# A change to a kernel

A Trainium2 kernel in raw Bass. Each change is traced through the code before it is run; then its result is given, and at the end why.

## The inputs

From the reference program:

~~~python
D_MODEL = 2048
BATCH = 1
SEQ = 256
DEPTH = 1
CHUNK = 64
Q_BLOCK = 128
HEAD_DIM = 64
N_HEADS_DIFF = D_MODEL // (4 * HEAD_DIM)
N_HEADS_SB = D_MODEL // (4 * HEAD_DIM)
N_HEADS_CH = D_MODEL // (4 * HEAD_DIM)
DIFF_WIDTH = N_HEADS_DIFF * 2 * HEAD_DIM
SB_WIDTH = N_HEADS_SB * HEAD_DIM
CH_WIDTH = N_HEADS_CH * HEAD_DIM
MIX_WIDTH = DIFF_WIDTH + SB_WIDTH + CH_WIDTH
QKV_WIDTH = 3 * MIX_WIDTH
LEFT_CHUNKS = 8
BAND = (LEFT_CHUNKS + 1) * CHUNK
MAX_REL = 128
N_REL = (CHUNK - 1) + MAX_REL + 1
D_FF = 5632
CONV_WIDTH = 3
NORM_EPS = 1e-6
SUBLN_EPS = 1e-5
ROPE_THETA = 500000.0
N_MEM = 256
EPS = 1e-6
MLA_HEADS = 8
MLA_NOPE = 128
MLA_ROPE = 64
MLA_V = 128
MLA_Q_LORA = 512
MLA_KV_LORA = 256
DSA_HEADS = 8
DSA_HEAD_DIM = 128
DSA_ROT = DSA_HEAD_DIM // 4
IDX_HEADS = 16
IDX_DIM = 64
IDX_ROT = IDX_DIM // 4
TOPK_MAX = 256
X_HEADS = 4
X_HEAD_DIM = 128
D_FF_2 = 4 * D_MODEL
MIX_WIDTH_2 = MLA_HEADS * MLA_V + DSA_HEADS * DSA_HEAD_DIM
D_IN = int(sum(IN_SPLITS))
def setup_inputs(seed=0):
    out = dict(first_inputs(seed))
    for name, value in second_inputs(seed + 1).items():
        if name != "x":
            out[name + "_2"] = value
    return out
def setup_inputs(seed=0):
    import zlib
    import numpy as np
    out = dict(_drawn_inputs(seed))
    spreads = {}
    factors = {'lambda_q2': 8.0,
     'conv_b': 3.6,
     'g_mix_2': 2.753,
     'g_cq_2': 8.0,
     'g_ckv_2': 8.0,
     'g_cross_2': 8.0,
     'g_mem_2': 8.0,
     'g_mlp_2': 9.619,
     'g_final_2': 7.873}
    for name, (base, spread) in spreads.items():
        noise = np.random.default_rng([zlib.crc32(name.encode()), seed]).standard_normal(out[name].shape)
        drawn = base * np.exp(spread * noise) if base else spread * noise
        out[name] = jnp.asarray(drawn.astype(out[name].dtype))
    for name, factor in factors.items():
        out[name] = (out[name] * factor).astype(out[name].dtype)
    return out
~~~

## The kernel

This version passes the check below. Parts that the changes do not touch are left out, as marked.

~~~python
from contextlib import ExitStack
import numpy as np
import concourse.bass as bass
from concourse import mybir
F32 = mybir.dt.float32
F32R = mybir.dt.float32r
I32 = mybir.dt.int32
ALU = mybir.AluOpType
ACT = mybir.ActivationFunctionType
AX_X = mybir.AxisListType.X
P = 128
TOK = 256
TT = TOK // P
D = 2048
DK = D // P
CHUNK = 64
# ... lines 17 to 19 left out
NH = 8
MIX = 2048
N_REL = 192
IDX_HEADS = 16
TOPK = 64
NEG = -1.0e30
TAKEN = -3.0e38
PHASE = 16
TURNED_COLS = 256
# ... lines 29 to 35 left out
EXPS = "natural_log_exp_and_others"
# ... lines 37 to 77 left out
        self.stage, self.source, self.kind, self.part = stage, source, kind, part
        self.kts, self.k0, self.first, self.width, self.fresh = kts, k0, first, width, fresh
# ... lines 80 to 86 left out
    def add(stage, source, kind, parts, kts, k0=0, width=STRAIGHT_COLS):
# ... lines 88 to 140 left out
ROPED0 = {"k_idx": 0, "k_r": 12, "q_idx": 24, "q_r": 36, "q_d": 48, "k_d": 60}
HEADS_NORMED = {"diff": 3, "sb": 5, "band": 7}
def build_program(nc, dram, out_dram):
# ... lines 144 to 162 left out
        elif g.stage in ADDING:
# ... lines 164 to 171 left out
    with ctx:
        def sbuf(name, shape, dt=F32, scope=ctx):
# ... lines 174 to 182 left out
        consts = sbuf("consts", [P, n_const])
        gains = sbuf("gains", [P, n_gain])
# ... lines 185 to 192 left out
        rel = sbuf("rel", [P, NH, TOK], F32, scope)
# ... lines 194 to 218 left out
        staging = sbuf("staging", [P, TT, 1024], F32, scope)
# ... lines 220 to 249 left out
        mT = sbuf("mT", [P, DK, 2, TOK], F32R, scope)
        memT = sbuf("memT", [P, DK, TOK], F32, scope)
# ... lines 252 to 254 left out
        mem = sbuf("mem", [P, TT, D], F32, scope)
# ... lines 256 to 262 left out
        token_rows = {"attn": row_attn, "ffn": row_ffn, "mem": row_mem, "cross": row_cross, "mlp": row_mlp}
        x_turned = y1[:, :, :].rearrange("p t d -> p (t d)").rearrange("p (k c) -> p k c", k=DK)
# ... lines 265 to 267 left out
        def const(name):
            a, b = const_at[name]
            return consts[:, a:b]
        def gain(name, k):
            a = gain_at[name][0]
            return gains[:, a + k:a + k + 1]
        def unit_source(u):
            g = groups[group_of[u]]
            k = u - g.first + (g.k0 // 2 if g.kind == "straight" else 0)
            return dram[g.source][g.part, k].rearrange("p k c -> p (k c)")
        unit_cols = [unit_source(u).shape[1] for u in range(n_units)]
# ... lines 279 to 289 left out
        def token_stat(col):
            return stats[:, col:col + 1]
# ... lines 292 to 297 left out
        def straight_in(stage):
# ... lines 299 to 301 left out
            both = {"q_rope": cT, "v_mla": cT[:, 4:6], "vx": mT, "out_early": mixedT}.get(stage, xT)
# ... lines 303 to 318 left out
        def copied_out(stage, part, t):
            if stage == "tail":
                return tail[:, t, :]
            dst, first = {"v": (v1, 0), "c_q": (c_q, 8), "q_idx": (staging, 0), "q_rope": (q_rope, 0),
                          "v_mla": (v_m, 0), "q_d": (staging, 2), "k_d": (staging, 4), "v_d": (v_d, 6),
# ... lines 324 to 326 left out
        def copied_scale(stage, t):
            if stage == "v":
                return token_stat(t)
            if stage in ("tail", "c_q", "q_idx", "q_d", "k_d", "v_d"):
                return token_stat(TT + t)
            return token_stat(2 + t) if stage == "vx" else 1.0
        def junk_of(stage, part, t):
            if stage in ("attn", "o_late"):
                return (v1 if stage == "attn" else y1)[:, t, part * 512:(part + 1) * 512]
            if stage == "out_late":
                return (a3_pT if t else a3_p)[:, part]
            if stage == "ox":
                return mem[:, t, part * 512:(part + 1) * 512]
# ... lines 340 to 360 left out
        def head_mask(family, t):
            m0 = token_tile(t)[1]
            return const("blocked")[:, m0:m0 + token_tile(t)[0]] if family == "mla" else index_of[t]
# ... lines 364 to 370 left out
        def tensor_program(e):
            done = [0]
            def input_landed(g, u):
                kt = g.k0 + (u - g.first + 1) * g.per - 1
                if g.stage.startswith("down1"):
                    e.wait_ge(s["act_lo1_done"], kt // 2 + 1)
                elif g.stage.startswith("down2"):
                    e.wait_ge(s["act_lo2_done"], kt // 2 + 1)
                else:
                    if g.stage == "qk":
                        e.wait_ge(s["x_lo"], kt + 1)
                    if g.stage == "kx":
# ... lines 383 to 389 stand in the diff
                        e.wait_ge(s["turned_lo"], 2 * (TURNED0[burst] + kt // 2 + 1))
            def product(u, c):
                g, out = groups[group_of[u]], group_banks(group_of[u])[c]
                cols, slot = unit_cols[u], u % SPLIT_SLOTS
                w_hi, w_lo = hi_w[:, slot, 0:cols], lo_w[:, slot, 0:cols]
# ... lines 395 to 400 stand in the diff
                    e.matmul(out[:, 0:g.width], in_hi[:, at, rows], w_lo[:, cols_k], start=False, stop=False)
                    last = e.matmul(out[:, 0:g.width], in_lo[:, at, rows], w_hi[:, cols_k],
                                    start=False, stop=(kt == g.kts - 1))
# ... lines 404 to 406 left out
            def high_products(u):
# ... lines 408 to 410 left out
                for c in range(2):
                    for k in range(g.per):
                        kt, at = (u - g.first) * g.per + k, k * TURNED_COLS + c * P
                        last = e.matmul(pair[c][:, :], hi_w[:, slot, at:at + P],
                                        both[:, kt].rearrange("p h t -> p (h t)"), start=(kt == 0),
                                        stop=(kt == g.kts - 1), skip_group_check=True)
                    if low_first(u):
                        last.then_inc(s["w_used"], 1)
            def low_products(u):
# ... lines 420 to 422 left out
                for c in range(2):
                    for k in range(g.per):
                        kt, at = (u - g.first) * g.per + k, k * TURNED_COLS + c * P
                        last = e.matmul(pair[c][:, 0:TOK], lo_w[:, slot, at:at + P], both[:, kt, 0, :],
                                        start=False, stop=(kt == g.kts - 1), skip_group_check=True)
# ... lines 428 to 436 left out
            def units(n):
                for u in range(done[0], done[0] + n):
                    g = groups[group_of[u]]
                    if g.kind != "turned":
                        e.wait_ge(s["w_lo"], u + 1)
                    if u == g.first and group_of[u] >= 2:
                        name, count = bank_out[group_of[u] - 2]
                        e.wait_ge(s[name], count)
                    if g.fresh:
                        input_landed(g, u)
                    if g.kind == "turned":
                        turned_products(u)
                        continue
                    for c in range(2):
                        product(u, c)
                done[0] += n
# ... lines 453 to 459 left out
            def turn(burst, src, first, n):
                for pair in range(first, first + n):
# ... lines 462 to 465 left out
                    for k in range(2):
                        for t in range(TT):
                            kt = 2 * pair + k
                            last = e.transpose(bank[:, k * TOK + t * P:k * TOK + (t + 1) * P],
                                               src[:, t, kt * P:(kt + 1) * P], const("ident"))
                    last.then_inc(s["turned_pe"], 1)
            def turn_x(burst, piece):
                if burst == "mix":
                    e.wait_ge(s["x_gained"], 2 * (piece + 1))
                else:
                    e.wait_ge(s["x_added"], add_count[{"ffn": "o_late", "cross": "out_late", "mlp": "ox"}[burst], piece])
                turn(burst, x, 2 * piece, 2)
            def spread_row(name, pairs):
# ... lines 479 to 481 left out
                e.matmul(banks[4][:, 0:TOK], const("ones"), token_rows[name][:, :],
                         start=True, stop=True).then_inc(s["row_spread"], 1)
            def turn_tiles(burst, src, tiles):
                for pair in range((tiles + 1) // 2):
# ... lines 486 to 488 left out
                    for tile in range(2 * pair, min(2 * pair + 2, tiles)):
                        for t in range(TT):
                            j = tile - 2 * pair
                            last = e.transpose(banks[4 + p % 4][:, j * TOK + t * P:j * TOK + (t + 1) * P],
                                               src[:, t, tile * P:(tile + 1) * P], const("ident"))
# ... lines 494 to 506 left out
            def diff_turn(i):
# ... lines 508 to 512 left out
                for k in range(W // P):
                    last = e.transpose(banks[6][:, k * P:(k + 1) * P], p[:, k * P:(k + 1) * P], const("ident"))
# ... lines 515 to 526 left out
            def sb_scores(tile):
                e.wait_ge(s["rowed"], max(row_count["qk", 20 + tile], row_count["qk", 16 + tile]))
                if tile == 0:
                    e.wait_ge(s["diff_maxed"], 4 * NH)
                else:
                    e.wait_ge(s["sb_lin"], 6 * tile - 1)
                for half in range(2):
                    rows, bank = slice(64 * half, 64 * half + 64), banks[4 + half]
# ... lines 535 to 538 left out
            def sb_suffix(h):
# ... lines 540 to 543 left out
                else:
                    e.wait_ge(s["diff_pT"], 2 * NH)
                e.matmul(bank[:, 0:TOK], const("after"), l[:, 0:TOK], start=True, stop=True, skip_group_check=True)
                e.matmul(bank[:, P:TOK], const("ones"), l[:, TOK:SBW], start=False, stop=True, skip_group_check=True)
                e.matmul(bank[:, TOK:SBW], const("after"), l[:, TOK:SBW], start=False, stop=True,
                         skip_group_check=True).then_inc(s["sb_suffixed"], 1)
            def sb_values(h):
# ... lines 551 to 554 left out
                else:
                    e.wait_ge(s["copied"], copy_count["v", 2])
                    e.wait_ge(s["diff_valued"], 4 * NH)
# ... lines 558 to 561 left out
            def band_scores(tile):
# ... lines 563 to 567 left out
                for half in range(2):
                    rows = slice(64 * half, 64 * half + 64)
                    for t in range(TT):
                        e.matmul(banks[4 + half][:, key_cols(t)], qkT[rows, 24 + tile, t * P:(t + 1) * P],
                                 qkT[rows, 28 + tile, 0:token_tile(t)[0]], start=True, stop=True,
                                 skip_group_check=True).then_inc(s["band_scored"], 1)
            def band_turn(i):
# ... lines 575 to 578 left out
                for k in range(W // P):
                    last = e.transpose(banks[6][:, k * P:(k + 1) * P], p[:, k * P:(k + 1) * P], const("ident"))
# ... lines 581 to 601 left out
            def idx_scores(h):
# ... lines 603 to 606 left out
                for t in range(TT):
                    for half in range(2):
                        rows = slice(64 * half, 64 * half + 64)
                        last = e.matmul(banks[4 + (h + half) % 4][:, key_cols(t)],
# ... lines 611 to 614 left out
            def mla_scores(tile):
# ... lines 616 to 620 left out
                for half in range(2):
                    for t in range(TT):
                        tokens, h = slice(t * P, (t + 1) * P), 2 * tile + half
                        e.matmul(banks[4 + half][:, key_cols(t)], q_nT[:, h, tokens], k_nT[:, h, 0:token_tile(t)[0]],
                                 start=(t == 0), stop=False, skip_group_check=True)
                for half in range(2):
                    rows = slice(64 * half, 64 * half + 64)
                    for t in range(TT):
                        tokens = slice(t * P, (t + 1) * P)
                        last = e.matmul(banks[4 + half][:, key_cols(t)], q_rT[rows, tile, tokens],
# ... lines 631 to 652 left out
            def head_turn(family, h):
# ... lines 654 to 659 left out
                tiles = (0, 2, 1, 3) if family == "cross" else (0, 1, 2)
                for at, tile in enumerate(tiles):
                    last = e.transpose(banks[6][:, at * P:(at + 1) * P], p[:, tile * P:(tile + 1) * P], const("ident"))
# ... lines 663 to 717 left out
            for step in range(NH + 3):
                if step >= 3:
                    sb_values(step - 3)
                if 2 <= step < NH + 2:
                    sb_suffix(step - 2)
                units((2, 2, 3, 3, 2, 3, 2, 3, 2, 3, 3)[step])
                if step < NH and step % 2 == 0:
                    sb_scores(step // 2)
            units(1)
            e.wait_ge(s["sb_valued"], 3 * NH)
# ... lines 728 to 736 left out
            turn("y1", y1, 6, 2)
            units(1 + 3)
            for piece in range(3):
# ... lines 740 to 748 stand in the diff
            e.wait_ge(s["row_copied"], 2)
            for piece in range(3):
# ... lines 751 to 764 left out
            e.wait_ge(s["tiled"], TILED0["q_idx"])
# ... lines 766 to 771 left out
            e.wait_ge(s["roped"], ROPED0["q_idx"] + 12)
            turn_tiles("q_idx", staging, 8)
            for h in range(0, IDX_HEADS, 2):
# ... lines 775 to 778 left out
            e.wait_ge(s["roped"], ROPED0["q_r"] + 12)
            e.wait_ge(s["idx_relued"], IDX_HEADS)
            turn_tiles("q_r", q_rope, 4)
            units(8 + 5 + 3)
            e.wait_ge(s["roped"], ROPED0["q_d"] + 12)
            turn_tiles("q_d", staging, 8)
            attend("mla", MLA_FILL)
            units(1)
            e.wait_ge(s["mla_lo"], 8)
            e.wait_ge(s["roped"], ROPED0["k_d"] + 12)
            turn_tiles("k_d", staging, 8)
# ... lines 790 to 792 left out
            e.wait_ge(s["dsa_lo"], 8)
# ... lines 794 to 802 left out
            spread_row("mem", TURNED0["mlp"])
# ... lines 804 to 822 left out
            units(2)
            for piece in range(3):
# ... lines 825 to 833 stand in the diff
        def scalar_program(e):
            done = [0]
# ... lines 836 to 844 left out
            def square_sum(src, col, junk):
# ... lines 846 to 848 left out
                e.activation(junk, src, ACT.Square, accum_out=token_stat(col)).then_inc(s["x_squared"], 1)
# ... lines 850 to 889 left out
            def straight_group(g, n):
                for t in range(TT):
# ... lines 892 to 895 left out
                    if g.stage not in ADDING:
                        out = copied_out(g.stage, g.part, t)
                        e.wait_ge(s["w_used"], 2 * g.last + 1 + t)
                        if g.stage == "q_d":
                            e.wait_ge(s["tiled_pe"], TILED0["q_idx"] + 4)
# ... lines 901 to 906 left out
                        if g.stage == "vx":
                            e.wait_ge(s["root_post"], 4 * (ROOT["mem"] + 1))
                        e.activation(out, group_banks(n)[t][:, 0:g.width], ACT.Copy,
                                     scale=copied_scale(g.stage, t)).then_inc(s["copied"], 1)
                    elif g.stage in ("o_late", "out_late", "ox"):
# ... lines 912 to 921 left out
            def units(n):
                for u in range(done[0], done[0] + n):
                    split_hi(u + SPLIT_SLOTS - 1)
                    if u in out_at:
                        g = groups[out_at[u]]
                        (turned_group if g.kind == "turned" else straight_group)(g, out_at[u])
                done[0] += n
# ... lines 929 to 931 left out
            def turn_hi(burst, gain_name, dst, first, n, dst0=0):
                for pair in range(first, first + n):
                    p = TURNED0[burst] + pair
                    e.wait_ge(s["turned_pe"], p + 1)
                    for k in range(2):
                        kt = 2 * pair + k
                        scale = gain(gain_name, kt) if gain_name else 1.0
                        e.activation(dst[:, dst0 + kt, 0, :], banks[4 + p % 4][:, k * TOK:(k + 1) * TOK], ACT.Copy,
# ... lines 940 to 942 left out
            def rms_squares(name, src, dst, col):
                for t in range(TT):
                    e.activation(dst[:, t, :], src[:, t, :], ACT.Square,
                                 accum_out=token_stat(col + t)).then_inc(s["rms_squared"], 1)
            def turn_tiles(burst, tiles, dst, scale=1.0):
                for pair in range((tiles + 1) // 2):
                    p, w = TILED0[burst] + pair, min(2, tiles - 2 * pair)
# ... lines 950 to 953 left out
            def fine_exp(quarters, rest, out, event):
                e.activation(out, quarters, ACT.Exp, bias=const("eighth"), scale=0.25).then_inc(s[event], 1)
                e.activation(rest, rest, ACT.Exp, bias=const("less_eighth"),
                             scale=0.25).then_inc(s[event], 1)
            def diff_values(i):
# ... lines 959 to 963 left out
                e.activation(banks[7][:, TOK:TOK + P], banks[7][:, 0:P], ACT.Square, scale=scale,
                             accum_out=head_ss(0, t, h)).then_inc(s["diff_valued"], 1)
# ... lines 966 to 975 left out
            def diff_dist(h):
                if h >= 2:
                    e.wait_ge(s["diff_maxed"], 4 * (h - 1))
                e.activation(scaled_dist[:, h % 2, :], const("dist"), ACT.Copy,
                             scale=4 * 2.0 ** -(h + 1)).then_inc(s["diff_dist"], 1)
            def sb_values(h):
# ... lines 982 to 985 left out
                for t in range(TT):
                    e.activation(banks[7][:, TOK + t * HD:TOK + (t + 1) * HD], banks[7][:, t * HD:(t + 1) * HD],
                                 ACT.Square, accum_out=head_ss(1, t, h)).then_inc(s["sb_valued"], 1)
            def sb_ln(h):
                l = a1_s[:, h % 3, 0:SBW]
                if h == 0:
                    e.wait_ge(s["diff_combined"], 10 * NH)
# ... lines 993 to 999 left out
                e.activation(l, l, ACT.Ln, bias=const("one")).then_inc(s["sb_ln"], 1)
# ... lines 1001 to 1004 left out
            def band_valued(i):
# ... lines 1006 to 1009 left out
                e.activation(banks[7][:, TOK:TOK + HD], banks[7][:, 0:HD], ACT.Square, scale=scale,
                             accum_out=head_ss(2, t, h)).then_inc(s["band_valued"], 1)
# ... lines 1012 to 1031 left out
            def head_exp(family, h):
# ... lines 1033 to 1035 left out
                for t in range(TT):
                    keys = head_rows(family, t)
                    e.wait_ge(s[f"{family}_soft"], h + 1 if family == "cross" else 2 * h + t + 1)
                    if family == "cross":
                        e.activation(p[:, keys], banks[4 + h % 2][:, keys], ACT.Exp, bias=small[:, t:t + 1],
                                     accum_out=small[:, 2 + t:3 + t]).then_inc(s["cross_exped"], 1)
                    else:
                        e.activation(p[:, keys], sc[:, keys], ACT.Exp, bias=small[:, t:t + 1], scale=-1.0,
                                     accum_out=small[:, 2 + t:3 + t]).then_inc(s[f"{family}_exped"], 1)
# ... lines 1045 to 1066 left out
            def turned_hi(dst, src, gain_name, piece):
                for kt in range(4 * piece, 4 * piece + 4):
                    e.activation(dst[:, kt, 0, :], src[:, kt, :], ACT.Copy,
                                 scale=gain(gain_name, kt)).then_inc(s["x_hi" if gain_name == "attn" else "mem_hi"], 1)
            def x_hi(piece):
                e.wait_ge(s[f"xT_landed{piece}"], 16)
                turned_hi(xT, x_turned, "attn", piece)
            def x_squares(t):
# ... lines 1075 to 1082 stand in the diff
            split_hi(0)
            x_hi(1)
            split_hi(1)
# ... lines 1086 to 1088 left out
            units(2)
            x_squares(0)
            units(2)
# ... lines 1092 to 1103 stand in the diff
                if 3 <= step < 19:
                    diff_turn(step - 3)
                if 2 <= step < 18:
# ... lines 1107 to 1112 left out
            e.preload_act_table_set(EXPS)
            for step in range(NH + 3):
                if step >= 3:
                    sb_values(step - 3)
                if 1 <= step < NH + 1:
                    sb_ln(step - 1)
                if 2 <= step < NH + 2:
# ... lines 1120 to 1129 left out
            e.preload_act_table_set(EXPS)
# ... lines 1131 to 1134 left out
            units(3)
            e.wait_ge(s["w_used"], 2 * (last_unit["o_early"] + 1))
            for piece in range(3):
# ... lines 1138 to 1147 stand in the diff
            units(6)
            e.wait_ge(s["w_used"], 2 * (last_unit["down1_1"] + 1))
            for piece in range(3):
# ... lines 1151 to 1162 left out
            rms_squares("ckv", c_kv, low_kv, 4)
# ... lines 1164 to 1170 left out
            rms_squares("cq", c_q, low_q, 6)
            root("cq", stats[:, 6:6 + TT], TT)
            units(3)
            turn_hi("cq", "cq", cT, 0, 2)
# ... lines 1175 to 1182 stand in the diff
                e.activation(idx_buffer(h), banks[4 + h % 4][:, 0:3 * P], ACT.Relu,
                             scale=64 ** -0.5).then_inc(s["idx_relued"], 1)
            units(1 + 3)
# ... lines 1186 to 1188 left out
            e.preload_act_table_set(EXPS)
# ... lines 1190 to 1196 left out
            e.preload_act_table_set(ROOTS)
            e.wait_ge(s["w_used"], 2 * (last_unit["out_early"] + 1))
            e.wait_ge(s["memT_landed"], 16)
            for piece in range(4):
                turned_hi(mT, memT, "mem", piece)
                units(1)
# ... lines 1203 to 1211 stand in the diff
            units(2)
            turn_x("cross", 3)
            root("cross", stats[:, 0:TT], TT)
            units(2 + 8 + 3)
            e.preload_act_table_set(EXPS)
# ... lines 1217 to 1231 left out
            e.preload_act_table_set(ROOTS)
            units(2)
            for piece in range(3):
# ... lines 1235 to 1244 stand in the diff
            units(n_units - done[0])
            for t in range(TT):
                square_of(groups[-1], t)
                e.wait_ge(s["x_squared"], squares[0])
                e.wait_ge(s["root_pre"], ROOT_PRE[ROOT[f"final{t}"]])
                e.activation(token_stat(64), token_stat(SUMS + 4 * t + 3), ACT.Sqrt, bias=token_stat(141),
# ... lines 1251 to 1254 left out
                e.activation(x[:, t, cols], x[:, t, cols], ACT.Copy,
                             scale=token_stat(t)).then_inc(s["final_scaled"], 1)
            e.wait_ge(s["final_scaled"], TT)
            e.dma_start(out_dram[P:TOK, 1024:], x[:, 1, 1024:]).then_inc(s["stored"], 16)
        def vector_program(e):
# ... lines 1260 to 1322 left out
            def add_straight(g, n, t):
# ... lines 1324 to 1328 left out
                if g.stage == "out_early":
# ... lines 1330 to 1340 left out
            def units(n):
                for u in range(done[0], done[0] + n):
                    split_lo(u + SPLIT_SLOTS - 1)
                    if u in out_at:
                        g = groups[out_at[u]]
                        (turned_group if g.kind == "turned" else straight_group)(g, out_at[u])
                done[0] += n
# ... lines 1348 to 1350 left out
            def mean_plus_eps(view, n, eps):
                root_step(e.tensor_scalar(view, view, 1.0 / n, eps, ALU.mult, ALU.add))
# ... lines 1353 to 1359 left out
                e.scalar_tensor_tensor(t, r, -0.5, v, ALU.mult, ALU.mult).then_inc(s["root_post"], 1)
                e.wait_ge(s["root_post"], 4 * n + 2)
                e.tensor_tensor(t, t, r, ALU.mult).then_inc(s["root_post"], 1)
                e.wait_ge(s["root_post"], 4 * n + 3)
                e.scalar_tensor_tensor(v, t, 1.5, r, ALU.add, ALU.mult).then_inc(s["root_post"], 1)
# ... lines 1365 to 1382 left out
            def final_rest(t):
                col, rest, rest_mean, less_half = SUMS + 4 * t, token_stat(140), token_stat(141), token_stat(142)
# ... lines 1385 to 1392 left out
            def final_scales(t):
                col, r, step, less_half, n = SUMS + 4 * t, token_stat(64), token_stat(128), token_stat(142), FINAL_POST + 4 * t
                e.wait_ge(s["x_squared"], SQUARED0["final0"] + 7 + t)
                e.wait_ge(s["root_pre"], roots[0])
                e.tensor_scalar(step, token_stat(col + 3), -0.5 / D, less_half, ALU.mult,
# ... lines 1398 to 1401 left out
                e.scalar_tensor_tensor(step, step, r, r, ALU.mult, ALU.mult).then_inc(s["root_post"], 1)
                e.wait_ge(s["root_post"], n + 3)
                e.scalar_tensor_tensor(token_stat(t), step, 1.5, r, ALU.add, ALU.mult).then_inc(s["root_post"], 1)
                e.wait_ge(s["root_post"], n + 4)
            def diagonal_row(name, col):
                scale = stats[:, col:col + TT].unsqueeze(2).to_broadcast([P, TT, P])
                e.tensor_tensor(token_rows[name][:, :].rearrange("p (t k) -> p t k", t=TT),
                                const("ident").unsqueeze(1).to_broadcast([P, TT, P]), scale,
# ... lines 1410 to 1413 left out
            def turn_lo(burst, gain_name, dst, first, n, dst0=0):
                for pair in range(first, first + n):
                    p = TURNED0[burst] + pair
                    e.wait_ge(s["turned_hi"], 2 * (p + 1))
                    for k in range(2):
                        kt = 2 * pair + k
                        scale = gain(gain_name, kt) if gain_name else 1.0
                        e.scalar_tensor_tensor(dst[:, dst0 + kt, 1, :], banks[4 + p % 4][:, k * TOK:(k + 1) * TOK],
# ... lines 1422 to 1425 left out
            def turned_lo(dst, src, gain_name, piece):
                hi, lo = ("x_hi", "x_lo") if gain_name == "attn" else ("mem_hi", "mem_lo")
                for kt in range(4 * piece, 4 * piece + 4):
                    e.wait_ge(s[hi], kt + 1)
                    e.scalar_tensor_tensor(dst[:, kt, 1, :], src[:, kt, :], gain(gain_name, kt),
                                           dst[:, kt, 0, :].bitcast(F32), ALU.mult, ALU.subtract).then_inc(s[lo], 1)
            def x_lo(piece):
                turned_lo(xT, x_turned, "attn", piece)
            def rms_scales(name, n, col):
                e.wait_ge(s["rms_squared"], RMS0[name] + TT)
                mean_plus_eps(stats[:, col:col + TT], n, 1e-6)
                root(name, stats[:, col:col + TT], TT)
            def rms_scaled(name, src, dst, n, col):
                rms_scales(name, n, col)
                for t in range(TT):
                    e.tensor_scalar(dst[:, t, :], src[:, t, :], token_stat(col + t), None,
                                    ALU.mult).then_inc(s["rms_normed"], 1)
            def head_norm(name, branch, c0, w, eps):
# ... lines 1444 to 1449 left out
                for t in range(TT):
                    view = y1[:, t, c0:c0 + 8 * w].rearrange("p (h c) -> p h c", c=w)
                    scale = ss1[:, 16 * branch + 8 * t:16 * branch + 8 * t + 8].unsqueeze(2).to_broadcast([P, 8, w])
                    e.tensor_tensor(view, view, scale, ALU.mult).then_inc(s["head_normed"], 1)
# ... lines 1454 to 1493 left out
            def sb_softplus(h):
# ... lines 1495 to 1500 left out
                else:
                    e.wait_ge(s["diff_turned"], 2 * NH)
# ... lines 1503 to 1505 left out
                e.tensor_tensor(diagonal, diagonal, const("causal").unsqueeze(1).to_broadcast([P, 2, P]),
# ... lines 1507 to 1516 left out
            def sb_weights(h):
# ... lines 1518 to 1522 left out
                e.tensor_tensor(diagonal, diagonal, const("causal").unsqueeze(1).to_broadcast([P, 2, P]),
                                ALU.mult).then_inc(s["sb_w"], 1)
            def band_soft(i):
# ... lines 1526 to 1533 left out
                if i == 0:
                    e.wait_ge(s["rel_masked"], NH)
                    e.wait_ge(s["sb_valued"], 3 * NH)
# ... lines 1537 to 1539 left out
                e.tensor_tensor_reduce(sc, scores, rel[:, h, m0:m0 + W], 1.0, TAKEN, ALU.add, ALU.max,
# ... lines 1541 to 1594 left out
            def attend(family, fill):
                for step in range(11):
# ... lines 1597 to 1601 left out
                        head_scale(family, step)
                    if family == "mla" and step == 6:
# ... lines 1604 to 1613 stand in the diff
                    if n:
                        e.wait_ge(s["roped"], n)
                    else:
                        e.wait_ge(s["trig_sin"], 2)
                    e.tensor_tensor(t1, x1, co, ALU.mult).then_inc(s["roped"], 1)
                    e.tensor_tensor(t2, x2, si, ALU.mult).then_inc(s["roped"], 1)
                    e.tensor_tensor(t3, x1, si, ALU.mult).then_inc(s["roped"], 1)
                    e.wait_ge(s["roped"], n + 2)
                    e.tensor_tensor(x2, x2, co, ALU.mult).then_inc(s["roped"], 1)
                    e.wait_ge(s["roped"], n + 3)
# ... lines 1624 to 1630 stand in the diff
                if name == "k_r":
                    e.wait_ge(s["tiled_pe"], 1)
                for j in range(2):
# ... lines 1634 to 1638 left out
            def trigonometry():
                e.wait_ge(s["pos_landed"], 16)
                step_of(trig, "trig_step", e.tensor_copy(posf[:, :], pos[:, :]))
                for t in range(TT):
                    step_of(trig, "trig_step", e.tensor_scalar(angle[:, t, :], const("freq"), posf[:, t:t + 1], None,
# ... lines 1644 to 1678 left out
            x_lo(2)
            split_lo(2)
            x_lo(3)
            e.wait_ge(s["warmed"], 1)
            units(5)
            token_scales("attn", 8)
            diagonal_row("attn", 0)
            units(3)
            spread_row("attn")
            for g in groups[0:2]:
# ... lines 1689 to 1700 stand in the diff
                    lams[:, 2 * j, :], lams[:, 2 * j, :], lams[:, 2 * j + 1, :], 1.0, 0.0, ALU.mult, ALU.add,
                    stats[:, 8 + j:9 + j]))
# ... lines 1703 to 1713 stand in the diff
                if 2 <= step < 18:
                    diff_combine(step - 2)
                units(2)
            e.wait_ge(s["diff_valued"], 4 * NH)
            head_norm("diff", 0, 0, 2 * HD, 1e-5)
            units(1)
            for step in range(NH + 3):
                if 2 <= step < NH + 2:
                    sb_log(step - 2)
                if 1 <= step < NH + 1:
                    sb_softplus(step - 1)
                if 2 <= step < NH + 2:
                    sb_weights(step - 2)
                units((2, 2, 3, 3, 2, 3, 2, 3, 2, 3, 3)[step])
            e.wait_ge(s["sb_valued"], 3 * NH)
# ... lines 1729 to 1735 left out
            e.wait_ge(s["band_valued"], 4 * NH)
            head_norm("band", 2, 1536, HD, 1e-6)
            units(2)
            turn_lo("y1", "y1", xT, 6, 2)
            units(3)
            for piece in range(3):
# ... lines 1742 to 1750 stand in the diff
            spread_row("ffn")
            units(last_unit["down1_1"] + 1 - done[0])
            units(6)
# ... lines 1754 to 1767 left out
            e.tensor_scalar(w_i, w_i, IDX_HEADS ** -0.5, None, ALU.mult).then_inc(s["w_idx_scaled"], 1)
# ... lines 1769 to 1774 left out
            units(3)
            for t in range(TT):
# ... lines 1777 to 1788 stand in the diff
                    if h == 0:
                        e.tensor_scalar(index_of[t], part, w, None, ALU.mult).then_inc(s["idx_added"], 1)
# ... lines 1791 to 1796 left out
            e.wait_ge(s["idx_added"], 2 * IDX_HEADS)
            rope("q_r", q_rope[:, :, :].rearrange("p t (h d) -> p t h d", d=64), 8, 32)
            units(3)
            for t in range(TT):
                W, m0 = token_tile(t)
                select_step(e.tensor_tensor(index_of[t], index_of[t], const("mask")[:, m0:m0 + W], ALU.add))
# ... lines 1803 to 1810 left out
            rope("q_d", staging[:, :, :].rearrange("p t (h d) -> p t h d", d=P), 8, 16)
# ... lines 1812 to 1816 left out
            for piece in range(4):
                turned_lo(mT, memT, "mem", piece)
# ... lines 1819 to 1824 left out
            rms_scales("mem", D, 2)
            diagonal_row("mem", 2)
# ... lines 1827 to 1831 left out
            spread_row("mem")
# ... lines 1833 to 1841 left out
            units(2)
            for piece in range(3):
# ... lines 1844 to 1852 stand in the diff
            spread_row("mlp")
            units(n_units - done[0])
            for t in range(TT):
# ... lines 1856 to 1858 left out
                for piece in range(2 if t else 3):
                    cols = slice(512 * piece, 512 * piece + 512)
                    e.tensor_scalar(x[:, t, cols], x[:, t, cols], token_stat(t), None,
                                    ALU.mult).then_inc(s["final_scaled_dve"], 1)
        def sync_program(e):
# ... lines 1864 to 1869 left out
            for piece in range(4):
                tiles = slice(4 * piece, 4 * piece + 4)
                e.dma_start(x_turned[:, tiles, :], dram["xT"][:, tiles, :]).then_inc(s[f"xT_landed{piece}"], 16)
                weights(piece, piece + 1)
            weights(4, 5)
            e.dma_start(x[:, 0, :], dram["x"][0:P, :]).then_inc(s["x_landed0"], 16)
            weights(5, 7)
            e.dma_start(x[:, 1, :], dram["x"][P:TOK, :]).then_inc(s["x_landed1"], 16)
            weights(7, 8)
            e.dma_start(gains[:, DK:], dram["gains"][:, DK:]).then_inc(s["gains_landed"], 16)
            e.dma_start(consts[:, P:], dram["consts"][:, P:]).then_inc(s["consts_landed"], 16)
# ... lines 1881 to 1890 left out
        def gpsimd_program(e):
            e.wait_ge(s["consts_landed"], 16)
            e.dma_start(lams[:, :, :], bass.AP(tensor=dram["lambdas"].tensor, offset=0,
                                               ap=[[0, P], [HD, 4], [1, HD]])).then_inc(s["lams_landed"], 16)
            e.dma_start(rel[:, :, :], dram["rel"]).then_inc(s["rel_landed"], 16)
            e.wait_ge(s["act_lo1_done"], PAIRS1)
            e.dma_start(steps1[:, :], bass.AP(tensor=dram["final_gain_1"].tensor, offset=0,
                                              ap=[[0, P], [1, D]])).then_inc(s["end_gain1_landed"], 16)
            e.wait_ge(s["x_squared"], SQUARED0["cross"])
            e.dma_start(pos[:, :], dram["positions"]).then_inc(s["pos_landed"], 16)
            e.wait_ge(s["dsa_scored"], 8)
            e.dma_start(memT[:, :, :], dram["memT"]).then_inc(s["memT_landed"], 16)
            e.dma_start(mem[:, :, :], dram["mem"].rearrange("(t p) d -> p t d",
                                                            p=P)).then_inc(s["mem_landed"], 16)
            e.wait_ge(s["act_lo2_done"], PAIRS2)
            e.dma_start(steps2[:, :], bass.AP(tensor=dram["final_gain"].tensor, offset=0,
# ... lines 1907 to 1913 left out
def lay_turned(w):
    k, c = w.shape
    per = min(4, k // P)
    return np.ascontiguousarray(w.reshape(k // P // per, per, P, c // TURNED_COLS, TURNED_COLS).transpose(3, 0, 2, 1, 4))
def lay_straight(w, width=STRAIGHT_COLS):
    k, c = w.shape
    return np.ascontiguousarray(w.reshape(k // P // 2, 2, P, c // width, width).transpose(3, 0, 2, 1, 4))
def lay_tokens(x):
    return np.ascontiguousarray(x.T.reshape(DK, P, TOK).transpose(1, 0, 2))
# ... lines 1923 to 1927 left out
def constants():
# ... lines 1929 to 1931 left out
    mask = np.where(k // CHUNK <= q // CHUNK, 0.0, NEG)
    parts = {
# ... lines 1934 to 1937 left out
        "mask": mask, "blocked": -mask,
        "dist": np.where(mask == 0.0, -np.abs(q - k), NEG),
# ... lines 1940 to 1943 left out
def kernel(**inputs):
# ... lines 1945 to 1950 left out
    gains = {
        "attn": i["attn_norm"][0], "ffn": i["ffn_norm"][0],
        "y1": np.concatenate([np.tile(i["diff_subln"][0], NH), i["sb_norm"][0].ravel(), i["ch_norm"][0].ravel()]),
        "conv0": i["conv_w"][0, 0], "conv1": i["conv_w"][0, 1], "conv2": i["conv_w"][0, 2], "convb": i["conv_b"][0],
        "mix": i["g_mix_2"][0], "cq": i["g_cq_2"][0], "ckv": i["g_ckv_2"][0], "cross": i["g_cross_2"][0],
        "mem": i["g_mem_2"][0], "mlp": i["g_mlp_2"][0],
    }
    arrays = {
        "x": i["x"][0], "mem": i["mem_2"][0], "xT": lay_tokens(i["x"][0]), "memT": lay_tokens(i["mem_2"][0]),
        "consts": constants(),
        "gains": np.concatenate([lay_gain(gains[n]) for n, _ in GAINS], axis=1),
        "lambdas": np.concatenate([i["lambda_q1"], i["lambda_k1"], i["lambda_q2"], i["lambda_k2"]]),
        "rel": lay_relative(i["rel_bias"][0]),
# ... lines 1964 to 1983 left out
    dram = {n[3:]: nc.dram_tensor(n, a.shape, mybir.dt.from_np(a.dtype), kind="ExternalInput").ap()
            for n, a in arrays.items()}
    out = nc.dram_tensor("out", (TOK, D), F32, kind="ExternalOutput").ap()
    build_program(nc, dram, out)
    r = run_bass_kernel_spmd(nc, [arrays], core_ids=[0])
    return r.results[0]["out"].reshape(1, TOK, D)
~~~

## The check

Each version is built for the chip and then run in the instruction-level simulator with its race detector on. The run must end, and the outputs must be finite and agree with the reference within bounds. A version can fail by a data race, a semaphore race, a deadlock, NaN or inf, wrong values, a read of memory that it has not written, or a refusal by the build. The simulator fills memory that was never written with NaN and refuses most reads of bytes that still belong to an earlier tile.

## Change 1, to the kernel above

~~~diff
--- before.py
+++ after.py
@@ -383,7 +383,7 @@
                         e.wait_ge(s["mem_lo"], kt + 1)
                     burst = {"o_early": "y1", "o_late": "y1", "gate": "ffn", "tail": "mix",
                              "q_nope": "cq", "k_nope": "ckv", "qx": "cross", "up2": "mlp"}.get(g.stage)
-                    heads = {"out_early": ("mla_lo", 0), "out_late": ("dsa_lo", 8), "ox": ("cross_lo", 0)}.get(g.stage)
+                    heads = {"out_early": ("mla_lo", 0), "out_late": ("dsa_lo", 8)}.get(g.stage)
                     if heads:
                         e.wait_ge(s[heads[0]], kt + 1 - heads[1])
                     if burst:
@@ -395,6 +395,8 @@
                 in_hi, in_lo = straight_in(g.stage)
                 for k in range(g.per):
                     kt = (u - g.first) * g.per + k
+                    if g.stage == "ox" and g.fresh and c == 0:
+                        e.wait_ge(s["cross_lo"], kt + 1)
                     at = kt if g.stage.startswith("down") else 12 + kt if g.stage == "ox" else g.k0 + kt
                     rows, cols_k = slice(c * P, (c + 1) * P), slice(k * g.width, (k + 1) * g.width)
                     e.matmul(out[:, 0:g.width], in_hi[:, at, rows], w_hi[:, cols_k], start=(kt == 0), stop=False)
@@ -740,9 +742,9 @@
                 units(1)
                 turn_x("ffn", piece)
                 units(1)
-            units(1)
+            units(2)
             turn_x("ffn", 3)
-            units(4)
+            units(3)
             spread_row("ffn", TURNED0["mix"])
             units(last_unit["down1_1"] + 1 - done[0])
             units(6)
@@ -825,9 +827,9 @@
                 units(1)
                 turn_x("mlp", piece)
                 units(1)
-            units(1)
+            units(2)
             turn_x("mlp", 3)
-            units(4)
+            units(3)
             spread_row("mlp", TURNED0["mlp"] + 8)
             units(n_units - 4 - done[0])
             last_units(4)
@@ -1075,8 +1077,8 @@
                 e.wait_ge(s[f"x_landed{t}"], 16)
                 for piece in range(4):
                     square_sum(x[:, t, 512 * piece:512 * piece + 512], SUMS + 4 * t + piece, junk_of("attn", piece, t))
+            e.dma_start(gains[:, 0:DK], dram["gains"][:, 0:DK]).then_inc(s["first_gains_landed"], 16)
             e.dma_start(consts[:, 0:P], dram["consts"][:, 0:P]).then_inc(s["ident_landed"], 16)
-            e.dma_start(gains[:, 0:DK], dram["gains"][:, 0:DK]).then_inc(s["first_gains_landed"], 16)
             e.preload_act_table_set(ROOTS)
             e.wait_ge(s["first_gains_landed"], 16)
             x_hi(0)
@@ -1092,12 +1094,12 @@
             x_squares(1)
             units(1)
             root("attn", stats[:, 0:TT], TT)
-            units(7)
+            units(6)
             e.wait_ge(s["gains_landed"], 16)
             e.wait_ge(s["lam_step"], 4)
+            e.preload_act_table_set(EXPS)
             fine_exp(lam_n.bitcast(I32), lam_x, lam_n, "lam_exped")
-            e.preload_act_table_set(EXPS)
-            units(13)
+            units(1 + 13)
             for step in range(20):
                 if step >= 4:
                     diff_values(step - 4)
@@ -1138,10 +1140,9 @@
                 units(1)
                 turn_x("ffn", piece)
                 units(1)
-            units(1)
+            units(2)
             e.wait_ge(s["w_used"], 2 * (last_unit["o_late"] + 1))
             turn_x("ffn", 3)
-            units(1)
             root("ffn", stats[:, 0:TT], TT)
             units(last_unit["down1_1"] + 1 - done[0])
             e.preload_act_table_set(ROOTS)
@@ -1175,8 +1176,8 @@
             units(11 + 3)
             turn_tiles("q_idx", 8, q_idxT)
             for h in range(IDX_HEADS):
-                if h % 4 == 0:
-                    units(2)
+                if h % 2 == 0:
+                    units(2 if h == 0 else 1 if h < IDX_HEADS - 2 else 0)
                 e.wait_ge(s["idx_scored"], h + 1)
                 if h >= 4:
                     e.wait_ge(s["idx_added"], 2 * (h - 3))
@@ -1203,9 +1204,12 @@
             turn_x("cross", 0)
             units(2)
             turn_x("cross", 1)
+            units(1)
             e.wait_ge(s["mem_landed"], 16)
-            rms_squares("mem", mem, mem, 2)
-            units(4 + 1)
+            for t in range(TT):
+                e.activation(mem[:, t, :], mem[:, t, :], ACT.Square,
+                             accum_out=token_stat(2 + t)).then_inc(s["rms_squared"], 1)
+                units(2)
             e.wait_ge(s["w_used"], 2 * (last_unit["out_late"] + 1))
             turn_x("cross", 2)
             root("mem", stats[:, 2:2 + TT], TT)
@@ -1235,10 +1239,9 @@
                 units(1)
                 turn_x("mlp", piece)
                 units(1)
-            units(1)
+            units(2)
             e.wait_ge(s["w_used"], 2 * (last_unit["ox"] + 1))
             turn_x("mlp", 3)
-            units(1)
             root("mlp", stats[:, 0:TT], TT)
             units(last_unit["down2_2"] + 1 - done[0])
             e.preload_act_table_set(ROOTS)
@@ -1604,10 +1607,11 @@
                         e.wait_ge(s["copied"], copy_count["k_d", 5])
                         rope("k_d", staging[:, :, :].rearrange("p t (h d) -> p t h d", d=P), 8, 16)
                     units(fill[step])
-            def rope(name, view, n_heads, half):
-                step, shape, n = 32 // half, [P, n_heads, half], ROPED0[name]
+            def rope(name, view, n_heads, half, tiles=range(TT)):
+                step, shape = 32 // half, [P, n_heads, half]
                 t1, t2, t3 = (r[:, 0:n_heads * half].rearrange("p (h f) -> p h f", h=n_heads) for r in rope_tmp)
-                for t in range(TT):
+                for t in tiles:
+                    n = ROPED0[name] + 6 * t
                     x1, x2 = view[:, t, :, 0:half], view[:, t, :, half:2 * half]
                     co = cos[:, t, 0:32:step].unsqueeze(1).to_broadcast(shape)
                     si = sin[:, t, 0:32:step].unsqueeze(1).to_broadcast(shape)
@@ -1624,7 +1628,6 @@
                     e.tensor_tensor(x1, t1, t2, ALU.subtract).then_inc(s["roped"], 1)
                     e.wait_ge(s["roped"], n + 4)
                     e.tensor_tensor(x2, x2, t3, ALU.add).then_inc(s["roped"], 1)
-                    n += 6
             def rotated_key(name, src, half):
                 rope(name, src.unsqueeze(2), 1, half)
                 e.wait_ge(s["roped"], ROPED0[name] + 12)
@@ -1689,12 +1692,6 @@
                 for c in range(2):
                     times_row("qk", 2 * g.part + c)
             units(2)
-            e.wait_ge(s["rel_landed"], 16)
-            for h in range(NH):
-                if h >= 4:
-                    units(1 - h % 2)
-                e.scalar_tensor_tensor(rel[:, h, :], rel[:, h, :], 4.0, const("mask"),
-                                       ALU.mult, ALU.add).then_inc(s["rel_masked"], 1)
             e.wait_ge(s["lams_landed"], 16)
             for j in range(2):
                 step_of(lam, "lam_step", e.tensor_tensor_reduce(
@@ -1703,11 +1700,18 @@
             step_of(lam, "lam_step", e.tensor_scalar(lam_n.bitcast(I32), lam_x, 4.0, -0.5, ALU.mult, ALU.add))
             step_of(lam, "lam_step", e.scalar_tensor_tensor(lam_x, lam_x, 4.0, lam_n.bitcast(I32),
                                                             ALU.mult, ALU.subtract))
+            units(2)
             e.wait_ge(s["lam_exped"], 2)
             step_of(lam, "lam_step", e.tensor_tensor(lam_x, lam_x, lam_n, ALU.mult))
             step_of(lam, "lam_step", e.tensor_tensor(stats[:, 10:11], stats[:, 9:10], stats[:, 8:9], ALU.subtract))
             step_of(lam, "lam_step", e.tensor_scalar(neg_lam, stats[:, 10:11], -0.2, None, ALU.add))
-            units(13)
+            units(1)
+            e.wait_ge(s["rel_landed"], 16)
+            for h in range(NH):
+                e.scalar_tensor_tensor(rel[:, h, :], rel[:, h, :], 4.0, const("mask"),
+                                       ALU.mult, ALU.add).then_inc(s["rel_masked"], 1)
+                units(1)
+            units(4)
             for step in range(20):
                 if 1 <= step < 17:
                     diff_soft(step - 1)
@@ -1742,9 +1746,8 @@
                 units(1)
                 turn_x("ffn", piece)
                 units(1)
-            units(1)
+            units(2)
             turn_x("ffn", 3)
-            units(1)
             token_scales("ffn", 8)
             diagonal_row("ffn", 0)
             units(3)
@@ -1777,12 +1780,14 @@
                 e.tensor_scalar(x[:, t, :], x[:, t, :], token_stat(t), None, ALU.mult).then_inc(s["x_scaled"], 1)
                 units(4)
             e.wait_ge(s["copied"], copy_count["q_idx", 1])
-            rope("q_idx", staging[:, :, :].rearrange("p t (h d) -> p t h d", d=64), IDX_HEADS, 8)
-            units(3)
+            for t in range(TT):
+                rope("q_idx", staging[:, :, :].rearrange("p t (h d) -> p t h d", d=64), IDX_HEADS, 8, [t])
+                units(1)
+            units(1)
             e.wait_ge(s["w_idx_scaled"], 1)
             for h in range(IDX_HEADS):
-                if h % 4 == 0:
-                    units(2)
+                if h % 2 == 0:
+                    units(2 if h == 0 else 1 if h < IDX_HEADS - 2 else 0)
                 e.wait_ge(s["idx_relued"], h + 1)
                 for t in range(TT):
                     w, part = tail[:, t, 384 + h:385 + h], idx_buffer(h)[:, key_cols(t)]
@@ -1844,9 +1849,8 @@
                 units(1)
                 turn_x("mlp", piece)
                 units(1)
-            units(1)
+            units(2)
             turn_x("mlp", 3)
-            units(1)
             token_scales("mlp", 8)
             diagonal_row("mlp", 0)
             units(3)
~~~

### Trace

1. The hunks in order.
 - H1/H2 (tensor): the `ox` wait on `cross_lo` moves from `input_landed` into `product`, once per k tile.
 - H3/H4 (tensor): one more unit before `turn_x("ffn"/"mlp", 3)`, one fewer after.
 - H5 (scalar): two start DMAs swap, into `gains[:, 0:DK]` and `consts[:, 0:P]`.
 - H6 (scalar): 7+13 units become 6+1+13, and the EXPS preload goes ahead of `fine_exp`.
 - H7/H10 (scalar) and H15/H18 (vector): 1, turn, 1 becomes 2, turn.
 - H8 and part of H16: finer units in the index loop.
 - H9: the two `mem` squares are separated by units.
 - H11/H12: `rope` takes a tile list and sets `n` per tile.
 - H13/H14: the `rel` masking moves behind the lambda steps.
 - H16 also splits rope q_idx around a unit.

2. `cross_lo`. The old call waited for `kt + 1` with kt the unit's last tile: 2, then 4. The new one waits for 1, 2, 3, 4, each ahead of the matmul reading `at = 12 + kt`. Is c = 1 uncovered? `for c in range(2): product(u, c)` runs c = 0 first on the same sequencer, so the c = 1 products follow the wait for both tiles. The `fresh` condition is that of `if g.fresh: input_landed(g, u)`. The lines that increment `cross_lo` are left out. The count uses the same head unit as `mla_lo` and `dsa_lo`, which reach 8 for 8 heads. Each operand is still behind its own count.

3. The DMA swap. Each transfer has its own semaphore, `first_gains_landed` and `ident_landed`, and each is waited to 16. The Trainium skill's DMA page says completion is not FIFO per issuing engine. No wait here infers one transfer from the other, so the new order carries nothing.

4. Lambda counts. The vector units after the first 8 were 2 + 2 + 13 = 17; now they are 2 + 2 + 1 + 8 + 4 = 17. Scalar was 7 + 13 = 20 and is 6 + 14 = 20. Can the two engines wait on each other? Scalar finishes 2+2+1 = 5 and then 6 units, 11 in all, and waits for `lam_step` 4. Vector reaches step 4 after 5+3+2 = 10 units, which need high splits that scalar has already made. Scalar then runs both exponentials without further vector work. Vector's `units(2)` reaches count 12 and may need scalar's twelfth unit, which comes after those exponentials; they depend only on the four steps already done. Vector then passes `lam_exped` 2. No cycle.

5. Lambda data. `fine_exp` reads `const("eighth")`. The gpsimd program waits for `consts_landed` before loading `lams`, and vector waits for `lams_landed` before the four steps, so `lam_step` 4 carries that order. The preload selects the table set before Exp, and Copy evacuations sit in every set by the skill's ScalarE page. `rel` is masked after `rel_landed`, eight increments as before, and its printed reader `band_soft` waits for `rel_masked` NH. `neg_lam` is still formed before the differential loop.

6. `rope`. For q_idx, `ROPED0` is 24: tile 0 uses n = 24, tile 1 uses n = 30, the values `n += 6` produced. For k_idx, tile 0 has n = 0 and takes the `trig_sin` branch, tile 1 waits for 6. Tile 1's wait for `roped` n covers reuse of `rope_tmp` by the finished tile 0. The interposed vector units total 1+1+1 = 3, as before; scalar's units up to there stand in its `units(11 + 3)` ahead of its q_idx evacuation.

7. The index loop. Units at h = 0, 2, ..., 12, 14 are 2, 1, 1, 1, 1, 1, 1, 0 = 8; the old loop gave 4 × 2 = 8. Cumulative counts at h = 0, 4, 8, 12 are 2, 4, 6, 8 in both. At h = 2 the count is 3 rather than 2: does scalar now ask for tensor work that needs a later Relu? At h = 2m the count is m+2 for m up to 6. The old code had this same relation at m = 2, 4, 6. Tensor's loop steps by head pairs, its unit placement being left out. With one unit per pair, unit m+1 follows pair 2m, whose banks need Relu only through 2m−3, while scalar has finished through 2m−1. Vector's unit needs the scalar split at the same h, and scalar's wait `idx_added` 2(h−3) needs only head h−4. That closes for the intermediate steps too.

8. `mem` squares. Scalar had 2 units, turn 1, squares, 5 units; now 1 unit, square, 2, square, 2, again 5. Would vector wait for square 2 while scalar needs vector's units? `root("mem")` on scalar follows `turn_x("cross", 2)`, unchanged. The vector lines before `rms_scales("mem")` are left out; if its burst order mirrors scalar's, its third turn comes first and the squares are already behind it. The two accumulators, columns 2 and 3, and the two increments are unchanged. Any vx evacuation needing `root_post` lies on the same side of the root as before.

9. The shifted `turn_x(..., 3)`. The loop holds 1 + 1 units per piece, six in all. With k units of `o_late` or `ox` done before it, the turn moves from count k+7 to k+8. Those stages have 4 parts of 4 k tiles at 2 per unit, 8 units. Does an up-projection unit now come before its own input? Units of four tiles need piece j at unit 8+j, so the fourth must not run before turn 3: k+8 ≤ 11, hence k ≤ 3. For mlp `units(2)` precedes the loop, after the cross attention, which points to k = 2: count 10, safe. For ffn, `turn("y1", y1, 6, 2)` is followed by `units(1 + 3)`, so k is at most 4. Vector has `units(3)` after `turn_lo("y1", "y1", xT, 6, 2)`, which points to k of at most 3: count at most 11, safe. Only k = 4 would lock; the group table is left out.

10. On scalar and vector the same shift keeps the total at two units before `root` and `token_scales`. Scalar's `w_used` wait for the last `o_late`/`ox` unit still guards tiles 12 to 15, and tensor issues that unit before the turn. The tensor totals 1+4 and 2+3 agree.

11. Weighing. Semaphore targets, unit totals and operands all balance. The riskiest shift is the extra tensor unit before the ffn turn 3; the vector's `units(3)` after its y1 turn supports that it fits. The riskiest new access, the `ox` product, is closed by `e.wait_ge(s["cross_lo"], kt + 1)`. A pass is forecast, with a deadlock as the residual risk.

Verdict before the run: it passes the check (chance of passing: 80 in 100).

### Result

The version failed with a data race.

~~~text
RaceCondition: Single-core race (core 0)
READ(consts) without proper synchronization with prior op WRITE(consts) that updates ident_landed to 16, but this READ only waited on ident_landed >= 0. The prior op is SDMA packets on HWDGE queue of Activation (qActDynamicHW) engines 0,1,2,3,4,5,6,7,8,9,10,11,12,13,14,15 (#1 on engine 0).
Prior Instruction I-1694 : ACT DMACopy out=[dt.float32@consts_set:[[1315, 128], [1, 128]]] in=[dt.float32@in_consts_set:[[1315, 128], [1, 128]]] queue=qActDynamicHW mode=Copy oob_is_err=True cce_op=AluOpType.bypass single_packet=False ant_dge_precooked=True  update:S[ident_landed]+=16
Current Instruction I-6217 : DVE TensorTensor wait:S[root_post]>=4 out=[dt.float32@row_attn_set:[[256, 128], [1, 256]]] in=[dt.float32@consts_set:[[1315, 128], [0, 2], [1, 128]], dt.float32@stats_set:[[192, 128], [1, 2], [0, 128]]] op=AluOpType.mult  update:S[row_diag]++1
~~~

## Trying a fix

The DVE `TensorTensor` I-6217, waiting on `root_post` 4, reads 128 columns of `consts` into `row_attn`: that is `diagonal_row("attn", 0)` with `const("ident")`. DMA I-1694 writes them and adds 16 to `ident_landed`, of which the read's ordering carries 0. Before the change the gains transfer came second on the same queue. Both cover 128 partitions, and by the Trainium skill's DMA page each engine's strongly ordered increment lands after its earlier writes. So scalar's `first_gains_landed` wait also carried the identity to vector, likely through `x_hi`. The swapped `dma_start` lines ended that; step 3 denied it. A repair can wait for a count of 16 on `ident_landed` ahead of vector's first identity read. Waiting there keeps the swap; later vector readers follow in program order, and tensor's likely through `row_diag`.

~~~diff
--- before.py
+++ after.py
@@ -1686,4 +1686,5 @@
             units(5)
             token_scales("attn", 8)
+            e.wait_ge(s["ident_landed"], 16)
             diagonal_row("attn", 0)
             units(3)
~~~

The wait names the transfer's own semaphore and full count, so the identity has landed before `row_attn` is formed. Scalar issues that transfer before its gains wait, and nothing vector does later is needed for it, so no cycle arises. Tensor's transposes likely follow the row product. What remains is a fault this race hid, chiefly the ffn turn at count k+8, whose group table is left out. A pass is likelier than not. Chance of passing: 83 in 100.

The patched version passed the check.

The run confirms that the wait ahead of `diagonal_row("attn", 0)` removes the race and that no later fault shows; the patched version was not run on a chip. The patch cures the fault and keeps the swap; vector only waits for data it reads. Tensor's cover through `row_diag` rests partly on left-out lines. The other hunks passed together, none tested alone.

## Why change 1 failed

The deciding rule is the one the try names: an SDMA engine's semaphore increment lands only after every earlier write of that engine. In the passing kernel, ScalarE's wait on the later gains transfer therefore protected the identity too: the printed `x_hi` calls follow that wait, and vector's `x_lo(2)` waits for their increments by `s[hi]` in `turned_lo` ahead of `diagonal_row("attn", 0)`.

After the swap nothing printed guarantees the order on a chip, and a late identity would spoil `row_attn`. Whether a chip would ever show it is unclear and not run.

The trace in hindsight. Step 3 went wrong: "No wait here infers one transfer from the other, so the new order carries nothing." It used the rule that completion is not FIFO per issuing engine and stopped short of the strongly ordered increment in the same passage. Its earlier sentence, that each semaphore "is waited to 16", has no printed support for `ident_landed`: in the kernel and the change, only `first_gains_landed` of the two has a printed wait. The step also never listed the readers of `consts[:, 0:P]`. `diagonal_row` prints `const("ident")` with no printed wait for `ident_landed`, which was enough to raise the suspicion, though left-out lines could have held one.

Step 5 uses `consts_landed` for `const("eighth")`, and the race report does not touch that. This semaphore belongs to `consts[:, P:]`, so its own transfer does not carry the identity columns. Step 11 repeats the error of step 3: "Semaphore targets, unit totals and operands all balance" leaves out the identity read, and the swap is missing from its list of risks.

Step 1 misnumbers the last hunk: the diff has 17 hunks, so its H18 is H17; nothing in the forecast turns on this.

Step 9's possible ffn lock was left at an unprinted unit count. The patched version keeps those unit shifts and passes, so no such deadlock occurred there.

To carry over. When two DMAs on one queue change places, list every reader of each destination and find the wait on that DMA's own semaphore, made by the reader or by an engine that the reader then waits for. A reader without one may have relied on the later DMA's full count, which covers the earlier transfer only on the engines both use.
